# A change to a kernel

A Trainium2 kernel in raw Bass. Each change is traced through the code before it is run; then its result is given, and at the end why.

## The inputs

From the reference program:

~~~python
D_MODEL = 1024
BATCH = 1
SEQ = 2048
DEPTH = 1
DEC_BATCH = 8
DEC_SEQ = 8
PAST_LEN = 2048
PAGE_SIZE = 128
D_MIX = D_MODEL
D_A = D_MIX // 2
HEAD_DIM_A = 64
N_HEADS_A = D_A // HEAD_DIM_A
DILATED_CONFIGS = ((128, 1), (512, 4), (2048, 16))
WINDOW_MAX = 2048
ATTN_BLOCK = 128
ATTN_SCALE = HEAD_DIM_A ** -0.5
NUM_BUCKETS = 32
REL_MAX_DIST = 2048
D_B = D_MIX - D_A
N_HEADS_B = 4
HEAD_V_B = D_B // N_HEADS_B
EXPAND_B = 128
D_F = N_HEADS_B * EXPAND_B
GLA_CHUNK = 64
IN_WIDTHS = (D_A, D_A, D_A, D_A, D_F, D_F, D_B, D_B)
D_IN = sum(IN_WIDTHS)
IN_SPLITS = [int(s) for s in np.cumsum(IN_WIDTHS)[:-1]]
ALPHA = (2.0 * DEPTH) ** 0.25
BETA = (8.0 * DEPTH) ** -0.25
NORM_EPS = 1e-5
kernel_name = "hymba_dilated_hgrn2_deepnorm_step"
_drawn_inputs = setup_inputs
def setup_inputs(seed: int = 0) -> dict:
    key = jax.random.key(seed)
    ks = jax.random.split(key, 12)
    win_buf = min(WINDOW_MAX, PAST_LEN)
    x_prompt = jax.random.normal(ks[0], (BATCH, SEQ, D_MODEL), jnp.float32)
    x_sample = jax.random.normal(ks[1], (DEC_BATCH, DEC_SEQ, D_MODEL), jnp.float32)
    cache_k = jax.random.normal(ks[2], (DEPTH, DEC_BATCH, win_buf, N_HEADS_A, HEAD_DIM_A), jnp.float32)
    cache_v = jax.random.normal(ks[3], (DEPTH, DEC_BATCH, win_buf, N_HEADS_A, HEAD_DIM_A), jnp.float32) * BETA
    state_hgrn = jax.random.normal(ks[4], (DEPTH, DEC_BATCH, N_HEADS_B, EXPAND_B, HEAD_V_B), jnp.float32) * 0.5
    col_scale = jnp.ones((D_IN,), jnp.float32)
    col_scale = col_scale.at[2 * D_A:3 * D_A].set(BETA)
    col_scale = col_scale.at[4 * D_A + 2 * D_F:4 * D_A + 2 * D_F + D_B].set(BETA)
    w_in = jax.random.normal(ks[5], (DEPTH, D_MODEL, D_IN), jnp.float32) * (D_MODEL ** -0.5) * col_scale
    w_out = jax.random.normal(ks[6], (DEPTH, D_MIX, D_MODEL), jnp.float32) * (D_MIX ** -0.5) * BETA
    rel_bias = jax.random.normal(ks[7], (NUM_BUCKETS, N_HEADS_A), jnp.float32) * 0.5
    lb_param = jax.random.normal(ks[8], (DEPTH + 1, D_F), jnp.float32) * 0.5
    hgrn_norm_g = 1.0 + 0.05 * jax.random.normal(ks[9], (DEPTH, HEAD_V_B), jnp.float32)
    ln_g = 1.0 + 0.05 * jax.random.normal(ks[10], (DEPTH, D_MODEL), jnp.float32)
    ln_b = 0.02 * jax.random.normal(ks[11], (DEPTH, D_MODEL), jnp.float32)
    return {"x_prompt": x_prompt, "x_sample": x_sample, "cache_k": cache_k, "cache_v": cache_v,
            "state_hgrn": state_hgrn, "w_in": w_in, "w_out": w_out, "rel_bias": rel_bias,
            "lb_param": lb_param, "hgrn_norm_g": hgrn_norm_g, "ln_g": ln_g, "ln_b": ln_b}
def setup_inputs(seed=0):
    import zlib
    import numpy as np
    out = dict(_drawn_inputs(seed))
    spreads = {}
    factors = {'rel_bias': 8.0, 'hgrn_norm_g': 4.879, 'ln_b': 2.835}
    for name, (base, spread) in spreads.items():
        noise = np.random.default_rng([zlib.crc32(name.encode()), seed]).standard_normal(out[name].shape)
        drawn = base * np.exp(spread * noise) if base else spread * noise
        out[name] = __import__('jax').numpy.asarray(drawn.astype(out[name].dtype))
    for name, factor in factors.items():
        out[name] = (out[name] * factor).astype(out[name].dtype)
    return out
~~~

## The kernel

This version passes the check below. Parts that the changes do not touch are left out, as marked.

~~~python
from contextlib import ExitStack
import numpy as np
import concourse.bass as bass
from concourse import mybir
F32 = mybir.dt.float32
F32R = mybir.dt.float32r
I32 = mybir.dt.int32
ALU = mybir.AluOpType
ACT = mybir.ActivationFunctionType
AX = mybir.AxisListType.X
P = 128
D = 1024
KD = D // P
T = 2048
NB, NT = 8, 8
TS = NB * NT
TT = T + TS
HA, DA = 8, 64
WA = HA * DA
NG = HA // 2
HB, DB = 4, 128
WB = HB * DB
WIN = 2048
DILS = (1, 4, 16)
NC = len(DILS)
# ... lines 26 to 34 left out
OW = DA + 2
# ... lines 36 to 44 left out
def shape_constants():
# ... lines 46 to 71 left out
    ss, st = np.arange(TS)[:, None], np.arange(TS)[None]
# ... lines 73 to 80 left out
    def sb(name, shape, dt=F32):
        return ctx.enter_context(nc.sbuf_tensor(name, shape, dt))
    def ps(name, shape):
        return ctx.enter_context(nc.psum_tensor(name, shape, F32))
    def sem(name):
        return ctx.enter_context(nc.semaphore(name))
# ... lines 87 to 91 left out
def shift_window(eng, win, n, copied):
    b, (keys, old_keys, values, old_values) = n // 2, win
    if n % 2:
        half = WIN // 2
# ... lines 96 to 105 left out
        sb, ps, sem = region(ctx, nc)
# ... lines 107 to 196 left out
def project_natural(nc, a, projT, projN, kwin_p, vwin_p, kwin_s, vwin_s, rep_p, rep_d, o_b, attn_s, state_out,
                    spare, w_landed, x_landed, first):
    NTL = T // P + 1
    NPASS, H = 2, 512
    NGR = 2 * NTL * NPASS
    FAR = WIN - 512
    NL, NH = WROWS * NT, (WIN - FAR) // 2
# ... lines 204 to 224 left out
    with nc.cleanup_on_exit(), ExitStack() as ctx:
        sb, ps, _ = region(ctx, nc)
        sem = nc.alloc_semaphore
# ... lines 228 to 239 left out
            sem(f"s_{n}") for n in ("landed", "v_landed", "stored", "chain", "bounded", "exped"))
        fk_done, q1_done, widened, a_done, a_kept = (sem(f"s_{n}") for n in ("fk_done", "q1_done", "widened", "a_done", "a_kept"))
        qem_done, khn_done, khm_done, ho_out = (sem(f"s_{n}") for n in ("qem_done", "khn_done", "khm_done", "o_out"))
        kt_done, ds_done, s_done, ho_done, mems = (sem(f"s_{n}") for n in ("t_done", "ds_done", "s_done", "o_done", "mems"))
# ... lines 244 to 246 left out
        e_done, r_done, t_done, pt_done, pv_done, o_done = (
# ... lines 248 to 260 left out
        sb, _, _ = region(ctx, nc)
# ... lines 262 to 269 left out
        mn, nm, den = sb("d_mn", [P, 4]), sb("d_nm", [P, 1]), sb("d_den", [P, 1])
# ... lines 271 to 276 left out
        with nc.Block() as block:
            @block.sync
            def _(sp):
# ... lines 280 to 288 left out
                def store(j):
                    n, u, t, c = rows(j), j % 2, tile_of(j) * P, j // NTL * 2 * H
                    sp.wait_ge(evacuated, 2 * j + 2)
                    sp.dma_start(projN[t:t + n, c:c + 2 * H], stage[0:n, u]).then_inc(stage_free[u], 16)
# ... lines 293 to 298 left out
                def store_attention(s):
                    sp.wait_ge(o_done, s + 1)
                    for h in range(HA):
                        r, c = Q * (h // 2) + NT * (h % 2), DA * (h % 2)
                        sp.dma_start(attn_s[s * NT:(s + 1) * NT, h * DA:(h + 1) * DA],
                                     out[r:r + NT, s % 2, c:c + DA]).then_inc(out_free[s % 2], 16)
# ... lines 305 to 343 left out
                for u in range(2):
                    sp.wait_ge(stage_free[u], 16 * NTL)
                    sp.wait_ge(out_free[u], 16 * HA * NB // 2)
            @block.gpsimd
            def _(pool):
# ... lines 349 to 371 left out
                pool.wait_ge(stage_free[0], 16 * (NTL // 2 + 1))
                pool.wait_ge(stage_free[1], 16 * (NTL // 2))
# ... lines 374 to 380 left out
            def _(dve):
                tt = nc.vector.tensor_tensor
                def split_x(j):
# ... lines 384 to 389 left out
                    tt(xlo[:, u, :, 0:n], xraw[:, u, :, 0:n], xhi[:, u, :, 0:n].bitcast(F32), ALU.subtract).then_inc(x_split, 1)
                def split_w(r, k):
                    c = slice(r % 2 * H, (r % 2 + 1) * H)
                    dve.wait_ge(w_hi, KD * r + k + 1)
                    tt(wlo[:, k, c], wraw[:, k], whi[:, k, c].bitcast(F32), ALU.subtract).then_inc(w_split, 1)
                def keep(n):
                    dve.wait_ge(a_done, n + 1)
# ... lines 397 to 401 left out
                    nc.vector.copy_predicated(at[:], m.unsqueeze(1).to_broadcast([TS, HB, TS]), a_ps[n % 2]).then_inc(a_kept, 1)
                def bounds():
                    dve.wait_ge(h_landed, 16 * 7)
                    tt(lbs_[:, 0], lbp[:, 0], lbp[:, 1], ALU.max).then_inc(chain, 1)
                    dve.wait_ge(chain, 1)
                    tt(lbp[:], lbp[:], lbs_[:, 0:1].to_broadcast([P, 2, HB]), ALU.subtract).then_inc(chain, 1)
                    dve.wait_ge(exped, 1)
                    tt(lbs_[:, 0], lbp[:, 0], lbp[:, 1], ALU.add).then_inc(chain, 1)
# ... lines 410 to 412 left out
                    tt(lbs_[:, 1], lbp[:, 0], lbs_[:, 0], ALU.mult).then_inc(chain, 1)
                    dve.wait_ge(chain, 5)
                    nc.vector.tensor_scalar(lbs_[:, 2], lbs_[:, 1], -1.0, 1.0, ALU.mult, ALU.add).then_inc(chain, 1)
                    dve.wait_ge(chain, 6)
                    nc.vector.tensor_scalar(lbs_[:, 3], lbs_[:, 2], -1.0, None, ALU.mult).then_inc(bounded, 1)
                def widen(n):
# ... lines 419 to 421 left out
                    dve.wait_ge(a_done, n + 2)
# ... lines 423 to 426 left out
                    tt(qv[:, :, 1], qv[:, :, 1], fv[:, :, 0, h - 1:h].to_broadcast([P, nb, h]), ALU.mult).then_inc(widened, 1)
                    tt(kv[:, :, 0], kv[:, :, 0], fv[:, :, 1, h - 1:h].to_broadcast([P, nb, h]), ALU.mult).then_inc(widened, 1)
                    dve.wait_ge(widened, 3 * n + 2)
                    tt(fv[:, :, 1, h - 1], fv[:, :, 1, h - 1], fv[:, :, 0, h - 1], ALU.mult).then_inc(widened, 1)
# ... lines 431 to 458 left out
                def scores(s):
                    dve.wait_ge(t_done, 2 * s)
# ... lines 461 to 463 left out
                    half, m0 = NL // 2, FAR // (2 * NT)
# ... lines 465 to 474 left out
                    nc.vector.tensor_reduce(nm[:], mn[:], AX, ALU.min).then_inc(nm_done, 1)
                def outputs(s):
# ... lines 477 to 480 left out
                    if s >= 2:
                        dve.wait_ge(out_free[s % 2], 16 * HA * (s // 2))
                    nc.vector.tensor_scalar(out[:, s % 2], o_ps, den[:], None, ALU.mult).then_inc(o_done, 1)
# ... lines 484 to 490 left out
                for n in range(NGR):
# ... lines 492 to 500 left out
                    if n in (0, 1):
                        for m in range(6 * n, min(6 * n + 6, len(parts))):
                            x, w = parts[m]
                            dve.wait_ge(b_product, m + 1)
                            nc.vector.tensor_copy(vec[:, x:x + w], bank[0:HA, m % 6, 0:w]).then_inc(b_copied, 1)
                    if n == HG - 1:
                        bounds()
                        dve.wait_ge(fk_done, 1)
                        tt(qd[:], q[:], fd[:], ALU.mult).then_inc(q1_done, 1)
# ... lines 510 to 523 left out
                    if n == FIRST - 1:
                        queries()
                        dve.wait_ge(bias_landed, 16 * HA)
# ... lines 527 to 532 left out
            def _(act):
# ... lines 534 to 544 left out
                def round_w(r, k):
                    c = slice(r % 2 * H, (r % 2 + 1) * H)
                    act.wait_ge(w_landed[k], 16 * (r + 1))
                    nc.scalar.activation(whi[:, k, c], wraw[:, k], ACT.Copy).then_inc(w_hi, 1)
                def evacuate(n):
# ... lines 550 to 554 left out
                    nc.scalar.activation(stage[0:m, u, g * H:(g + 1) * H], acc[0:m, n % 2],
                                         ACT.Copy if j < NTL else ACT.Silu).then_inc(evacuated, 1)
# ... lines 557 to 573 left out
                for n in range(NGR):
# ... lines 575 to 583 left out
                    if n == HG + NLV:
                        act.wait_ge(kt_done, 1)
                        nc.scalar.activation(khn[:], kt_ps, ACT.Copy).then_inc(khn_done, 1)
                    if n == DELTA - 1:
                        act.wait_ge(ho_done, 1)
                        nc.scalar.activation(host[:], ho_ps, ACT.Copy).then_inc(ho_out, 1)
# ... lines 590 to 601 left out
                    if c == 0:
# ... lines 603 to 605 left out
                        nc.scalar.activation(prob[:], prob[:], ACT.Exp, bias=nm[:], scale=-1.0, accum_out=den[:]).then_inc(e_done, 1)
                    if c == 2:
                        act.wait_ge(t_done, 2 * s + 1)
                        act.wait_ge(pv_done, s)
                        turn(s, True, False)
                    if c == 3:
                        act.wait_ge(t_done, 2 * s + 2)
                        turn(s, False, True)
            @block.tensor
            def _(pe):
# ... lines 616 to 629 left out
                def level(n):
# ... lines 631 to 640 left out
                    mm.then_inc(a_done, 1)
# ... lines 642 to 673 left out
                def turn(s, first, last):
                    for b in range(first, last):
                        mm = pe.transpose(t_ps[0:rows_of[b], b // 4 % 2, (b % 4) * P:(b % 4 + 1) * P], prob[:, ktiles[b]], ident[:])
                    mm.then_inc(t_done, 1)
# ... lines 678 to 690 left out
                for n in range(NGR):
                    group(n)
                    if n in (0, 1):
                        pe.wait_ge(b_landed, 32)
                        for m in range(6 * n, min(6 * n + 6, len(parts))):
# ... lines 696 to 698 left out
                            pe.matmul(bank[0:HA, m % 6, 0:w], table[:], exp_sb[:, x:x + w], start=True, stop=True).then_inc(b_product, 1)
# ... lines 700 to 726 left out
def load_segment(sp, projT, s, q, sg, landed):
    u, t0 = s % 2, s * SEG
    sp.dma_start(sg[:, u], projT[12:16, :, t0:t0 + SEG].rearrange("h p t -> p h t")).then_inc(landed[u], 16)
    sp.dma_start(q[:, u], projT[8:12, :, t0:t0 + SEG].rearrange("h p t -> p h t")).then_inc(landed[u], 16)
def hgrn_prompt(nc, projT, projN, o_b, state_out, first):
    NG2 = HB // 2
    ND = 2 * NG2
    NL = len(PLEVELS)
    NA = ND + NL * NG2
    NU = NL * NG2
    with ExitStack() as ctx:
        sb, ps, sem = region(ctx, nc)
# ... lines 739 to 751 left out
        fk_done, q1_done, a_done, upd_done, mask_done = (sem(f"h_{n}") for n in ("fk_done", "q1_done", "a_done", "upd_done", "mask_done"))
        k_upd = sem("h_k_upd")
        t_done, khn_done, ds_done, s_done, o_done, o_out = (
            sem(f"h_{n}") for n in ("t_done", "khn_done", "ds_done", "s_done", "o_done", "o_out"))
        TURN, DELTA, OUT = (0, 1, 2, 3), (4, 6, 8, 10), (5, 7, 9, 11)
        with nc.Block() as block:
            @block.sync
            def _(sp):
                def load(s):
                    u, t0 = s % 2, s * SEG
                    if s >= 2:
                        sp.wait_ge(fk_done, s - 1)
                        sp.wait_ge(q1_done, NG2 * (s - 1))
                        sp.wait_ge(a_done, NA * (s - 2) + ND)
# ... lines 766 to 787 left out
            def _(act):
                def decays(s):
                    u = s % 2
                    act.wait_ge(qk_landed[u], 32 * (s // 2 + 1))
                    if s >= 2:
                        act.wait_ge(s_done, NCK * (s - 1) + 1)
                        act.wait_ge(t_done, NCK * (s - 1))
# ... lines 795 to 800 left out
                def outputs(s):
                    u = s % 2
                    for c in range(NCK):
                        act.wait_ge(t_done, NCK * s + c + 1)
                        if s >= 2:
                            act.wait_ge(ds_done, NCK * (s - 2) + c + 1)
                        nc.scalar.activation(khn[:, u, c], t_ps[:], ACT.Copy).then_inc(khn_done, 1)
                    if s >= 2:
                        act.wait_ge(ost_free[u], 16 * (s // 2))
                    for c in range(NCK):
                        act.wait_ge(o_done, NCK * s + c + 1)
                        nc.scalar.activation(ost[:, u, c], o_ps[:, c % 2], ACT.Copy).then_inc(o_out, 1)
# ... lines 813 to 822 left out
            def _(dve):
                tt = nc.vector.tensor_tensor
# ... lines 825 to 829 left out
                def first_products(s):
# ... lines 831 to 835 left out
                    for g in range(NG2):
                        c = slice(2 * g, 2 * g + 2)
                        tt(qd[:, u, c], q[:, u, c], fd[:, u, c], ALU.mult).then_inc(q1_done, 1)
                def widen(s, n, g):
# ... lines 840 to 844 left out
                    tt(kv[:, :, 0], kv[:, :, 0], fv[:, :, 1, h - 1:h].to_broadcast([P, nb, h]), ALU.mult).then_inc(k_upd, 1)
                    dve.wait_ge(k_upd, NU * s + NG2 * n + g + 1)
                    tt(fv[:, :, 1, h - 1], fv[:, :, 1, h - 1], fv[:, :, 0, h - 1], ALU.mult).then_inc(upd_done, 1)
# ... lines 848 to 874 left out
                for s in range(NSEG):
                    first_products(s)
                    for j in range(NA):
                        dve.wait_ge(a_done, NA * s + j + 1)
# ... lines 879 to 888 left out
            def _(pe):
                def score(s, j):
# ... lines 891 to 893 left out
                    if j < ND:
# ... lines 895 to 900 left out
                        mm.then_inc(a_done, 1)
# ... lines 902 to 910 left out
                    mm.then_inc(a_done, 1)
                def turn_keys(s, c):
# ... lines 913 to 918 left out
                    mm.then_inc(t_done, 1)
# ... lines 920 to 958 left out
def attention_prompt(nc, projT, projN, rep_p, ident_d, partials):
# ... lines 960 to 983 left out
    with ExitStack() as ctx:
        sb, ps, sem = region(ctx, nc)
# ... lines 986 to 995 left out
        landed = [sem(f"a_landed{u}") for u in range(2)]
        stage_free = [sem(f"a_stage_free{w}") for w in range(2)]
        const, s_done, p_done, p_turn, e_done = (sem(f"a_{n}") for n in ("const", "s_done", "p_done", "p_turn", "e_done"))
        t_done, pt_done, pv_done, o_out = (sem(f"a_{n}") for n in ("t_done", "pt_done", "pv_done", "o_out"))
# ... lines 1000 to 1002 left out
        NLD = 6
        with nc.Block() as block:
            @block.sync
            def _(sp):
# ... lines 1007 to 1016 left out
                def load_values(g):
                    u = g % 2
                    for c, d in enumerate(DILS):
                        rows = projN[0:T, g * P:(g + 1) * P].rearrange("(j p r) d -> p r j d", p=P, r=d)
                        dst = v[:, u, c].rearrange("p (r j) d -> p r j d", r=d)
                        if c == 1:
                            for j in range(NBK // d):
                                sp.dma_start(dst[:, :, j], rows[:, :, j]).then_inc(landed[u], 16)
                        else:
                            sp.dma_start(dst[:, 0] if d == 1 else dst[:, :, 0], rows[:, 0] if d == 1 else rows[:, :, 0]
                                         ).then_inc(landed[u], 16)
# ... lines 1028 to 1033 left out
                for g in range(NG):
                    for c, d in enumerate(DILS):
                        w = (NC * g + c) % 2
                        sp.wait_ge(o_out, NGRP * g + NGRP // NC * (c + 1) + 2)
# ... lines 1038 to 1052 left out
                for w in range(2):
                    sp.wait_ge(stage_free[w], 16 + 64 * NC * NG // 2)
            @block.gpsimd
            def _(pool):
                def load(g, x, w):
                    for half in range(2):
                        pool.dma_start(raw[half * DA:(half + 1) * DA, w], projT[w * NG + g, x * DA:(x + 1) * DA, 0:T]
                                       ).then_inc(raw_landed[w], 16)
                def split(g, x, w):
# ... lines 1062 to 1069 left out
                    if w == 0:
                        r = slice(DA, P)
                        nc.gpsimd.tensor_tensor(hi[r], raw[r, w], hi[r].bitcast(F32), ALU.subtract).then_inc(lo_done, 1)
                    else:
                        nc.gpsimd.tensor_tensor(plain[2][:, x], raw[:, w], hi.bitcast(F32), ALU.subtract).then_inc(lo_done, 1)
# ... lines 1075 to 1098 left out
            def stage_slot(u, c):
                return (NC * u + c) % 2
            @block.vector
            def _(dve):
# ... lines 1103 to 1105 left out
                with dve.Fori(0, NG // 2) as i:
                    for n in range(2 * NU + 3):
                        if n < 2 * NU:
# ... lines 1109 to 1112 left out
                            if n % (NU // NC) == 0:
                                k = len([1 for m in range(NC * u + c) if m % 2 == w])
                                dve.wait_ge(stage_free[w], 16 + 64 * (NC * i + k))
                            dve.wait_ge(t_done, 2 * NU * i + n + 1)
                            dve.wait_ge(s_done, 2 * NU * (i + 1) + n + 1)
                            dve.sem_inc(p_turn, 1)
                            for y in range(2):
                                m = P * block_keys(c, b + y)[2]
                                ins = nc.vector.tensor_tensor_reduce(
                                    prob[:, n % 4, y, 2 * P - m:], s_ps[:, n % 3, y * 2 * P + 2 * P - m:(y + 1) * 2 * P],
                                    bias[:, u, x, c, 2 * P - m:], -SCALE, 3e38, ALU.add, ALU.min,
                                    stage[:, w, b + y, x, DA + 1:DA + 2])
                            ins.then_inc(p_done, 1)
                        if n >= 3:
# ... lines 1127 to 1130 left out
                            dve.wait_ge(t_done, 2 * NU * i + m + 5)
# ... lines 1132 to 1134 left out
            def _(act):
                with act.Fori(0, NG // 2) as i:
                    for n in range(2 * NU + 5):
                        if n < 2 * NU:
                            u, c, x, b = unit(n)
                            act.wait_ge(p_done, 2 * NU * i + n + 4)
                            for y in range(2):
                                m = P * block_keys(c, b + y)[2]
                                pr = prob[:, n % 4, y, 2 * P - m:]
                                st = stage[:, stage_slot(u, c), b + y, x]
                                ins = nc.scalar.activation(pr, pr, ACT.Exp, bias=st[:, DA + 1:DA + 2], scale=-1.0,
                                                           accum_out=st[:, DA:DA + 1])
                            ins.then_inc(e_done, 1)
                        m = n - 5
                        if m >= 0 and m % 4 == 3:
                            u, c, x, b = unit(m - 3)
                            act.wait_ge(pv_done, 2 * NU * i + m + 4)
                            nc.scalar.activation(stage[:, stage_slot(u, c), b:b + 8, x, 0:DA],
                                                 o_ps[:, (m // 4) % 2].rearrange("p (b d) -> p b d", d=DA),
                                                 ACT.Copy).then_inc(o_out, 1)
            @block.tensor
            def _(pe):
# ... lines 1157 to 1160 left out
                pe.sem_inc(t_done, 4)
                pe.sem_inc(pv_done, 3)
                pe.sem_inc(s_done, 2 * NU)
                with pe.Fori(0, NG // 2) as i:
# ... lines 1165 to 1167 left out
                    for n in range(2 * NU + 4):
# ... lines 1169 to 1183 left out
                        if 2 <= n < 2 * NU + 2:
# ... lines 1185 to 1191 left out
                            mm.then_inc(t_done, 1)
                        if n >= 4:
                            m = n - 4
                            u, c, x, b = unit(m)
                            if m % NU == 0:
                                pe.wait_ge(landed[u], 16 * NLD * (i + 1))
                            pe.wait_ge(pt_done, 2 * NU * i + m + 4)
                            if m % 4 == 0:
                                pe.wait_ge(o_out, 2 * NGRP * i + m // 4 + 1)
                            ts = tiles(c, b)
                            for a, (y, vt, _) in enumerate(ts):
                                col = (2 * (m % 4) + y) * DA
                                mm = pe.matmul(o_ps[:, (m // 4) % 2, col:col + DA], probT[:, m % 3, a],
                                               v[:, u, c, vt, x * DA:(x + 1) * DA],
                                               start=(a == 0 or ts[a - 1][0] != y),
                                               stop=(a == len(ts) - 1 or ts[a + 1][0] != y))
                            mm.then_inc(pv_done, 1)
def merge_and_project(nc, x_all, partials, attn_s, projN, o_b, w_o, norm_g, ln_g, ln_b, ident_d, y, copied):
    NTL = T // P
    H = 512
    NALL = NTL + 1
    rows_in = [P] * NTL + [TS]
    with ExitStack() as ctx:
        sb, ps, sem = region(ctx, nc)
        ident = sb("m_ident", [P, P])
        wraw = sb("m_wraw", [P, KD, D])
        whi, wlo = sb("m_whi", [P, KD, D], F32R), sb("m_wlo", [P, KD, D], F32R)
        ngt, lgb, lbb = sb("m_ngt", [DB, 1]), sb("m_lgb", [P, D]), sb("m_lbb", [P, D])
        half = sb("m_half", [P, HB])
        xt = sb("m_x", [P, 4, D])
        pt = sb("m_part", [P, 2, NC, HA, OW])
        gate, ob = sb("m_gate", [P, 2, 2, H]), sb("m_ob", [P, 2, H])
        mn, wexp, wd, dsum = sb("m_mn", [P, HA]), sb("m_wexp", [P, NC, HA]), sb("m_wd", [P, NC, HA]), sb("m_dsum", [P, HA])
        mixa = sb("m_mixa", [TS, H])
        sq, ms, rs = sb("m_sq", [P, 2, HB, DB]), sb("m_ms", [P, 2, HB]), sb("m_rs", [P, 2, HB])
# ... lines 1227 to 1233 stand in the diff
        landed, x_landed, y_free = ([sem(f"m_{n}{u}") for u in range(2)] for n in ("landed", "x_landed", "y_free"))
        w_landed = [sem(f"m_w_landed{k}") for k in range(KD)]
        sq_done, eps_done, rs_done, mn_done, d_done, wexp_done = (
# ... lines 1237 to 1244 stand in the diff
            def _(sp):
                def load(t):
                    n, u, rows = rows_in[t], t % 2, slice(t * P, t * P + rows_in[t])
                    if t == NTL:
                        sp.dma_start(mixa[0:n, :], attn_s).then_inc(landed[u], 16)
                    else:
                        sp.dma_start(pt[0:n, u], partials[:, rows, :, :].rearrange("c p h w -> p c h w")).then_inc(landed[u], 16)
                    sp.dma_start(ob[0:n, u], o_b[rows, :]).then_inc(landed[u], 16)
                    sp.dma_start(gate[0:n, u, 1], projN[rows, 3 * WA:4 * WA]).then_inc(landed[u], 16)
                    sp.dma_start(gate[0:n, u, 0], projN[rows, 2 * WA:3 * WA]).then_inc(landed[u], 16)
                def load_x(t):
                    n = rows_in[t]
                    sp.dma_start(xt[0:n, t % 4], x_all[t * P:t * P + n, :]).then_inc(x_landed[t % 2], 16)
                def store(t):
                    n = rows_in[t]
                    sp.wait_ge(y_done, t + 1)
                    sp.dma_start(y[t * P:t * P + n, :], yt[0:n, t % 2]).then_inc(y_free[t % 2], 16)
                load(0)
                sp.dma_start(ident[:], ident_d).then_inc(const, 16)
                sp.dma_start(ngt[:], norm_g.rearrange("o d -> d o")).then_inc(const, 16)
                for k in range(KD):
                    sp.dma_start(wraw[:, k], w_o[:, k, :]).then_inc(w_landed[k], 16)
                load(1)
                for dst, src in ((lgb[:], ln_g), (lbb[:], ln_b)):
                    sp.dma_start(dst, src[0:1, :].to_broadcast([P, D])).then_inc(const, 16)
                load_x(0)
                load_x(1)
                for t in range(NALL):
                    if t + 2 < NALL:
                        sp.wait_ge(mix_done, t + 1)
                        load(t + 2)
                        if t >= 2:
                            sp.wait_ge(zr, t - 1)
# ... lines 1278 to 1280 left out
                store(NALL - 2)
                store(NALL - 1)
                sp.wait_ge(copied, 32 * 2 * NB)
                sp.wait_ge(y_free[0], 16 * (NTL // 2 + 1))
                sp.wait_ge(y_free[1], 16 * (NTL // 2))
            @block.scalar
            def _(act):
                def squares(t):
                    n, u = rows_in[t], t % 2
                    act.wait_ge(landed[u], 16 * NLD * (t // 2 + 1))
                    if t >= 2:
                        act.wait_ge(eps_done, t - 1)
                    for h in range(HB):
                        ins = nc.scalar.activation(sq[0:n, u, h], ob[0:n, u, h * DB:(h + 1) * DB], ACT.Square,
                                                   scale=DB ** -0.5, accum_out=ms[0:n, u, h:h + 1])
                    ins.then_inc(sq_done, 1)
                def exponentials(t):
                    act.wait_ge(d_done, t + 1)
                    nc.scalar.activation(wexp[:], wd[:], ACT.Exp).then_inc(wexp_done, 1)
                def split_weights(k):
                    act.wait_ge(w_landed[k], 16)
                    nc.scalar.activation(whi[:, k], wraw[:, k], ACT.Copy).then_inc(w_hi, 1)
                def round_mix(t):
                    n, u = rows_in[t], t % 2
                    act.wait_ge(t_done, t + 1)
                    if t >= 2:
                        act.wait_ge(z_done, t - 1)
                    if t == 0:
                        act.wait_ge(const, 16 * 4)
                    tp = t_ps[:, u].rearrange("p g (k n) -> p g k n", k=4)
# ... lines 1311 to 1316 stand in the diff
                    split_weights(k)
                round_mix(0)
                for k in range(4, KD):
                    split_weights(k)
                squares(1)
                for t in range(1, NALL):
                    if t < NTL:
# ... lines 1324 to 1330 stand in the diff
                pool.wait_ge(half_set, 1)
                def inverse_rms(t):
                    n, u = rows_in[t], t % 2
                    pool.wait_ge(sq_done, t + 1)
                    nc.gpsimd.tensor_scalar(ms[0:n, u], ms[0:n, u], EPS, None, ALU.add).then_inc(eps_done, 1)
                    pool.wait_ge(eps_done, t + 1)
# ... lines 1337 to 1380 stand in the diff
                    tt(dsum[r], wd[r, 0], wd[r, 1], ALU.add).then_inc(a_step, 1)
                    dve.wait_ge(a_step, AS * t + 2)
                    tt(dsum[r], dsum[r], wd[r, 2], ALU.add).then_inc(a_step, 1)
                    dve.wait_ge(a_step, AS * t + 3)
                    nc.vector.reciprocal(dsum[r], dsum[r]).then_inc(a_step, 1)
                    dve.wait_ge(a_step, AS * t + 4)
                    tt(wexp[r], wexp[r], dsum[r].unsqueeze(1).to_broadcast([n, NC, HA]), ALU.mult).then_inc(a_step, 1)
                    dve.wait_ge(a_step, AS * t + 5)
                    po = pt[r, u].rearrange("p c h w -> p (c h) w")[:, :, 0:DA]
                    wv = wexp[r].rearrange("p c h -> p (c h)").unsqueeze(2).to_broadcast([n, NC * HA, DA])
                    tt(po, po, wv, ALU.mult).then_inc(a_step, 1)
                    dve.wait_ge(a_step, AS * t + 6)
# ... lines 1393 to 1401 stand in the diff
                    dve.wait_ge(x_landed[w], 16 * (t // 2 + 1))
                    dve.wait_ge(z_done, t + 1)
                    for g in range(2):
                        c = slice(g * H, (g + 1) * H)
                        ins = stt(z[r, c], xt[r, t % 4, c], ALPHA, z_ps[r, w, g], ALU.mult, ALU.add)
                    ins.then_inc(zr, 1)
                    dve.wait_ge(zr, t + 1)
                    for g in range(2):
                        ins = nc.vector.bn_stats(st[r, g], z[r, g * H:(g + 1) * H])
                    ins.then_inc(bn_done, 1)
                    dve.wait_ge(bn_done, t + 1)
                    nc.vector.bn_aggr(mv[r], st[r].rearrange("p a b -> p (a b)")).then_inc(mv_done, 1)
                    dve.wait_ge(mv_done, t + 1)
                    if t >= 1:
                        dve.wait_ge(rstd_done, t)
                    nc.vector.tensor_scalar(vr[r], mv[r, 1:2], EPS, None, ALU.add).then_inc(vr_done, 1)
                def normalise(t):
                    n, w = rows_in[t], t % 2
                    r = slice(0, n)
                    if t >= 2:
                        dve.wait_ge(y_free[w], 16 * (t // 2))
# ... lines 1423 to 1431 stand in the diff
                    if t >= 2:
                        dve.wait_ge(z_done, t - 1)
                    tp = t_ps[:, u].rearrange("p g (k n) -> p g k n", k=4)
                    tt(mlo[:, u, 0:4, 0:n], tp[:, 0, :, 0:n], mhi[:, u, 0:4, 0:n].bitcast(F32), ALU.subtract)
                    stt(mlo[:, u, 4:8, 0:n], tp[:, 1, :, 0:n], ngt[:, 0:1], mhi[:, u, 4:8, 0:n].bitcast(F32),
                        ALU.mult, ALU.subtract).then_inc(mlo_done, 1)
                combine(0)
                rest_of_mix(0)
                for k in range(KD):
                    dve.wait_ge(w_hi, k + 1)
                    tt(wlo[:, k], wraw[:, k], whi[:, k].bitcast(F32), ALU.subtract).then_inc(w_lo, 1)
# ... lines 1443 to 1449 stand in the diff
                for t in (NALL - 2, NALL - 1):
                    residual(t)
                    normalise(t)
            @block.tensor
            def _(pe):
                def transposes(t):
                    n, u = rows_in[t], t % 2
                    pe.wait_ge(mix_done, t + 1)
                    if t >= 2:
                        pe.wait_ge(mlo_done, t - 1)
                    for k in range(KD):
                        mm = pe.transpose(t_ps[:, u, k // 4, (k % 4) * P:(k % 4) * P + n], mix[0:n, u, k * P:(k + 1) * P],
                                          ident[0:n, 0:n])
                    mm.then_inc(t_done, 1)
                def project(t):
                    n, w = rows_in[t], t % 2
                    pe.wait_ge(mlo_done, t + 1)
                    if t >= 2:
                        pe.wait_ge(zr, t - 1)
                    for k in range(KD):
                        if t == 0:
                            pe.wait_ge(w_lo, k + 1)
                        for a, (m, ww) in enumerate(((mhi, whi), (mhi, wlo), (mlo, whi))):
                            for g in range(2):
                                mm = pe.matmul(z_ps[0:n, w, g], m[:, w, k, 0:n], ww[:, k, g * H:(g + 1) * H],
                                               start=(k == 0 and a == 0), stop=(k == KD - 1 and a == 2))
                    mm.then_inc(z_done, 1)
                pe.wait_ge(const, 16 * 4)
                transposes(0)
                for t in range(1, NALL):
                    transposes(t)
                    project(t - 1)
                project(NALL - 1)
def build(nc, a, o):
# ... lines 1484 to 1487 left out
    rep_p, rep_d = dram("rep_p", [P, HA, NC * LB]), dram("rep_d", [NT, HA, LD])
    o_b = dram("o_b", [TT, WB])
    attn_s = dram("attn_s", [TS, WA])
    partials = dram("partials", [NC, T, HA, OW])
    with ExitStack() as whole:
        _, _, sem = region(whole, nc)
# ... lines 1494 to 1497 left out
        with ExitStack() as ctx:
# ... lines 1499 to 1501 left out
            first["bounds"] = sb("bounds", [P, 4, HB])
            first["lmask"], first["dmask"] = sb("lmask", [P, len(PLEVELS), CH // 2], I32), sb("dmask", [P, CH], I32)
            first["ident"], first["qg"] = sb("ident3", [P, P]), sb("qg", [P, 4 * HB * SEG])
            halves = first["qg"][:].rearrange("p (a u h t) -> p a u h t", a=2, u=2, h=HB)
# ... lines 1506 to 1512 left out
def kernel(x_prompt, x_sample, cache_k, cache_v, state_hgrn, w_in, w_out, rel_bias, lb_param, hgrn_norm_g,
# ... lines 1514 to 1519 left out
    arrays = {
# ... lines 1521 to 1529 left out
        "lbT": A(lb_param).reshape(2, HB, P).transpose(2, 0, 1),
# ... lines 1531 to 1533 left out
    outs = {
        "y": [TT, D], "kwin_p": [NG, P, T], "vwin_p": [T, WA],
        "kwin_s": [NB, WA, 2, WROWS, NT], "vwin_s": [NB, WIN, WA],
        "hgrn_p": [HB, DB, DB], "hgrn_s": [NB, HB, DB, DB],
# ... lines 1538 to 1546 left out
    return (g["y"][:T].reshape(1, T, D), g["y"][T:].reshape(NB, NT, D),
            g["kwin_p"].reshape(1, 1, HA, DA, T).transpose(0, 1, 4, 2, 3), g["vwin_p"].reshape(1, 1, T, HA, DA),
            g["kwin_s"].transpose(0, 3, 2, 4, 1).reshape(1, NB, WIN, HA, DA),
            g["vwin_s"].reshape(1, NB, WIN, HA, DA),
            g["hgrn_p"].reshape(1, 1, HB, DB, DB), g["hgrn_s"].reshape(1, NB, HB, DB, DB))
~~~

## The check

Each version is built for the chip and then run in the instruction-level simulator with its race detector on. The run must end, and the outputs must be finite and agree with the reference within bounds. A version can fail by a data race, a semaphore race, a deadlock, NaN or inf, wrong values, a read of memory that it has not written, or a refusal by the build. The simulator fills memory that was never written with NaN and refuses most reads of bytes that still belong to an earlier tile. The race detector takes semaphore waits and drains, with what follows from them, as order. Queue order serves between TensorE's matmuls and transposes, except in the row-tile case below; on another engine it does not order a compute instruction's write after an earlier compute instruction's read, whatever the distance. It also counts as data races, when nothing orders them, two engines on one PSUM bank and 32-partition quadrant, reads included; two matmuls from different row tiles of one tiling mode into one bank and quadrant; and two Pool instructions in which different Q7 cores both read or both write the same 16 partitions, the cores being counted from each operand's start partition. A wait on an engine's compute instruction covers its earlier compute instructions. Most reads of SBUF or PSUM bytes last written under another tensor's name are refused, padding included.

## Change 1, to the kernel above

~~~diff
--- before.py
+++ after.py
@@ -1227,7 +1227,7 @@
         mix = sb("m_mix", [P, 2, D])
         mhi, mlo = sb("m_mhi", [P, 2, KD, P], F32R), sb("m_mlo", [P, 2, KD, P], F32R)
         z = sb("m_z", [P, D])
-        st, mv, vr, rstd = sb("m_st", [P, 2, 6]), sb("m_mv", [P, 2]), sb("m_vr", [P, 1]), sb("m_rstd", [P, 1])
+        st, mv, vr, rstd = sb("m_st", [P, 2, 6]), sb("m_mv", [P, 2]), sb("m_vr", [P, 1]), sb("m_rstd", [P, 2])
         yt = sb("m_y", [P, 2, D])
         t_ps, z_ps = ps("m_t_ps", [P, 2, 2, H]), ps("m_z_ps", [P, 2, 2, H])
         const, w_hi, w_lo, half_set = sem("m_const"), sem("m_w_hi"), sem("m_w_lo"), sem("m_half_set")
@@ -1237,8 +1237,9 @@
             sem(f"m_{n}") for n in ("sq_done", "eps_done", "rs_done", "mn_done", "d_done", "wexp_done"))
         a_step, mix_done, t_done, mhi_done, mlo_done, z_done = (
             sem(f"m_{n}") for n in ("a_step", "mix_done", "t_done", "mhi_done", "mlo_done", "z_done"))
-        zr, bn_done, mv_done, vr_done, rstd_done, yc_done, y_done = (
-            sem(f"m_{n}") for n in ("zr", "bn_done", "mv_done", "vr_done", "rstd_done", "yc_done", "y_done"))
+        zr, bn_done, mv_done, vr_done, rstd_done, yc_done, ys_done, y_done = (
+            sem(f"m_{n}") for n in ("zr", "bn_done", "mv_done", "vr_done", "rstd_done", "yc_done", "ys_done", "y_done"))
+        a_done, og_done, b_done = sem("m_a_done"), sem("m_og_done"), sem("m_b_done")
         NLD = 4
         with nc.Block() as block:
             @block.sync
@@ -1311,6 +1312,11 @@
                     nc.scalar.activation(mhi[:, u, 0:4, 0:n], tp[:, 0, :, 0:n], ACT.Copy)
                     nc.scalar.activation(mhi[:, u, 4:8, 0:n], tp[:, 1, :, 0:n], ACT.Copy,
                                          scale=ngt[:, 0:1]).then_inc(mhi_done, 1)
+                def scale_y(t):
+                    n, w = rows_in[t], t % 2
+                    act.wait_ge(yc_done, t + 1)
+                    act.wait_ge(rstd_done, t + 1)
+                    nc.scalar.activation(yt[0:n, w], yt[0:n, w], ACT.Copy, scale=rstd[0:n, w:w + 1]).then_inc(ys_done, 1)
                 squares(0)
                 exponentials(0)
                 for k in range(4):
@@ -1324,7 +1330,11 @@
                         exponentials(t)
                     if t + 1 < NALL:
                         squares(t + 1)
+                    if t >= 3:
+                        scale_y(t - 3)
                     round_mix(t)
+                for t in range(NALL - 3, NALL):
+                    scale_y(t)
             @block.gpsimd
             def _(pool):
                 nc.gpsimd.memset(half[:], -0.5).then_inc(half_set, 1)
@@ -1337,44 +1347,62 @@
                     if t >= 2:
                         pool.wait_ge(mix_done, t - 1)
                     nc.gpsimd.tensor_tensor(rs[0:n, u], ms[0:n, u], half[0:n], ALU.pow).then_inc(rs_done, 1)
+                def recurrent_part(t):
+                    n, u = rows_in[t], t % 2
+                    pool.wait_ge(landed[u], 16 * NLD * (t // 2 + 1))
+                    if t >= 2:
+                        pool.wait_ge(t_done, t - 1)
+                    b = mix[0:n, u, H:2 * H]
+                    nc.gpsimd.tensor_tensor(b, ob[0:n, u], gate[0:n, u, 1], ALU.mult).then_inc(og_done, 1)
+                    pool.wait_ge(og_done, t + 1)
+                    pool.wait_ge(rs_done, t + 1)
+                    bh = b.rearrange("p (h d) -> p h d", h=HB)
+                    nc.gpsimd.tensor_tensor(bh, bh, rs[0:n, u].unsqueeze(2).to_broadcast([n, HB, DB]), ALU.mult).then_inc(b_done, 1)
+                def attention_part(t):
+                    n, u = rows_in[t], t % 2
+                    a = mix[0:n, u, 0:H]
+                    if t < NTL:
+                        pool.wait_ge(a_done, t + 1)
+                    pool.wait_ge(b_done, t + 1)
+                    nc.gpsimd.tensor_tensor(a, a if t < NTL else mixa[0:n], gate[0:n, u, 0], ALU.mult).then_inc(mix_done, 1)
                 def inverse_deviation(t):
-                    n = rows_in[t]
+                    n, w = rows_in[t], t % 2
                     pool.wait_ge(vr_done, t + 1)
-                    nc.gpsimd.tensor_tensor(rstd[0:n], vr[0:n], half[0:n, 0:1], ALU.pow).then_inc(rstd_done, 1)
+                    if t >= 2:
+                        pool.wait_ge(ys_done, t - 1)
+                    nc.gpsimd.tensor_tensor(rstd[0:n, w:w + 1], vr[0:n], half[0:n, 0:1], ALU.pow).then_inc(rstd_done, 1)
+                def add_bias(t):
+                    n, w = rows_in[t], t % 2
+                    pool.wait_ge(ys_done, t + 1)
+                    nc.gpsimd.tensor_tensor(yt[0:n, w], yt[0:n, w], lbb[0:n], ALU.add).then_inc(y_done, 1)
                 inverse_rms(0)
-                inverse_rms(1)
-                for t in range(2, NALL):
-                    inverse_rms(t)
-                    inverse_deviation(t - 2)
-                inverse_deviation(NALL - 2)
-                inverse_deviation(NALL - 1)
+                for t in range(NALL + 3):
+                    if t + 1 < NALL:
+                        inverse_rms(t + 1)
+                    if t < NALL:
+                        recurrent_part(t)
+                        attention_part(t)
+                    if t >= 3:
+                        add_bias(t - 3)
+                    if 2 <= t < NALL + 2:
+                        inverse_deviation(t - 2)
             @block.vector
             def _(dve):
                 tt, stt = nc.vector.tensor_tensor, nc.vector.scalar_tensor_tensor
-                AS = 8
+                AS = 7
                 def combine(t):
                     n, u = rows_in[t], t % 2
                     r = slice(0, n)
-                    sample = t == NTL
                     dve.wait_ge(landed[u], 16 * NLD * (t // 2 + 1))
-                    if not sample:
-                        nmx = pt[r, u, :, :, DA + 1]
-                        tt(mn[r], nmx[:, 0], nmx[:, 1], ALU.min).then_inc(mn_done, 1)
-                        dve.wait_ge(mn_done, 2 * t + 1)
-                        tt(mn[r], mn[r], nmx[:, 2], ALU.min).then_inc(mn_done, 1)
-                        dve.wait_ge(mn_done, 2 * t + 2)
-                        tt(wd[r], mn[r].unsqueeze(1).to_broadcast([n, NC, HA]), nmx, ALU.subtract).then_inc(d_done, 1)
-                    dve.wait_ge(rs_done, t + 1)
+                    nmx = pt[r, u, :, :, DA + 1]
+                    tt(mn[r], nmx[:, 0], nmx[:, 1], ALU.min).then_inc(mn_done, 1)
+                    dve.wait_ge(mn_done, 2 * t + 1)
+                    tt(mn[r], mn[r], nmx[:, 2], ALU.min).then_inc(mn_done, 1)
+                    dve.wait_ge(mn_done, 2 * t + 2)
+                    tt(wd[r], mn[r].unsqueeze(1).to_broadcast([n, NC, HA]), nmx, ALU.subtract).then_inc(d_done, 1)
                     if t >= 2:
                         dve.wait_ge(t_done, t - 1)
-                    for h in range(HB):
-                        c = slice(h * DB, (h + 1) * DB)
-                        last = stt(mix[r, u, H + h * DB:H + (h + 1) * DB], ob[r, u, c], rs[r, u, h:h + 1], gate[r, u, 1, c],
-                                   ALU.mult, ALU.mult)
                     a = mix[r, u, 0:H]
-                    if sample:
-                        tt(a, mixa[r], gate[r, u, 0], ALU.mult).then_inc(mix_done, 1)
-                        return
                     dve.wait_ge(wexp_done, t + 1)
                     tt(wd[r], wexp[r], pt[r, u, :, :, DA], ALU.mult).then_inc(a_step, 1)
                     dve.wait_ge(a_step, AS * t + 1)
@@ -1393,9 +1421,7 @@
                     av = a.rearrange("p (h d) -> p h d", h=HA)
                     tt(av, pt[r, u, 0, :, 0:DA], pt[r, u, 1, :, 0:DA], ALU.add).then_inc(a_step, 1)
                     dve.wait_ge(a_step, AS * t + 7)
-                    tt(av, av, pt[r, u, 2, :, 0:DA], ALU.add).then_inc(a_step, 1)
-                    dve.wait_ge(a_step, AS * t + 8)
-                    tt(a, a, gate[r, u, 0], ALU.mult).then_inc(mix_done, 1)
+                    tt(av, av, pt[r, u, 2, :, 0:DA], ALU.add).then_inc(a_done, 1)
                 def residual(t):
                     n, w = rows_in[t], t % 2
                     r = slice(0, n)
@@ -1423,9 +1449,6 @@
                     if t == 0:
                         dve.wait_ge(const, 16 * 4)
                     stt(yt[r, w], z[r], mv[r, 0:1], lgb[r], ALU.subtract, ALU.mult).then_inc(yc_done, 1)
-                    dve.wait_ge(yc_done, t + 1)
-                    dve.wait_ge(rstd_done, t + 1)
-                    stt(yt[r, w], yt[r, w], rstd[r], lbb[r], ALU.mult, ALU.add).then_inc(y_done, 1)
                 def rest_of_mix(t):
                     n, u = rows_in[t], t % 2
                     dve.wait_ge(mhi_done, t + 1)
@@ -1443,7 +1466,8 @@
                 combine(1)
                 rest_of_mix(1)
                 for t in range(2, NALL):
-                    combine(t)
+                    if t < NTL:
+                        combine(t)
                     residual(t - 2)
                     rest_of_mix(t)
                     normalise(t - 2)
~~~

### Trace

1. Hunks in order.
 - `rstd` grows from [P, 1] to [P, 2], 4 bytes more per partition.
 - New semaphores are `ys_done`, `a_done`, `og_done` and `b_done`.
 - ACT gains `scale_y(t)`, in place on `yt[0:n, w]`, called for t-3 inside the loop (t >= 3) and for the last three tiles after it.
 - Pool gains `recurrent_part`, `attention_part` and `add_bias`. `inverse_deviation` now writes column w, and the Pool loop is rebuilt over NALL + 3 trips.
 - DVE's `combine` loses the recurrent products, the gate product, the sample branch and the `rs_done` wait. `AS` becomes 7, and its last add increments `a_done`.
 - `normalise` loses its second `stt` and the waits on `yc_done` and `rstd_done`.
 - The DVE loop calls `combine(t)` only for t < NTL.
 - `mix_done` and `y_done` now come from Pool.

2. Sizes: T = 2048, so NTL = 16 and NALL = 17. Tile 16 has 64 rows. The `rstd` growth is trivial.

3. Operand legality. The new Pool instructions touch `mix`, `ob`, `gate`, `rs`, `mixa`, `yt` and `lbb`, all made with `sb(...)`. The Trainium skill states that GpSimd cannot touch PSUM, and none of these is PSUM. Every new Pool operand starts at partition 0, so core k keeps to its own 16 partitions. `scale_y` passes a [n, 1] `scale`, the same form as the existing `scale=ngt[:, 0:1]`. These hold.

4. Does Pool read `lbb` before it lands? `add_bias(0)` waits `ys_done` >= 1, which follows `scale_y(0)`, which waits `yc_done` >= 1. That increment comes after DVE's `dve.wait_ge(const, 16 * 4)`. The four const loads are ident, ngt, lgb and lbb, 64 in all, so the chain covers `lbb`.

5. Counting `a_step`: with `AS = 7`, `combine` makes the `wd` product (1), two dsum adds (2, 3), the reciprocal (4), the `wexp` product (5), the `po` product (6) and the first `av` add (7). The waits run up to `AS * t + 7`, so tile t+1 starts at 7(t+1). The count agrees.

6. `rstd` slots: `inverse_deviation(t)` waits `ys_done` >= t-1, meaning `scale_y(t-2)` has finished reading that column. `vr` is rewritten only after `rstd_done` >= t. Both are ordered.

7. Start-up on each queue, since `mix_done` has moved to Pool. Can the first trip proceed?
 - Pool: `pool.wait_ge(half_set, 1)` passes, then `inverse_rms(0)` waits `sq_done` >= 1. Then comes loop trip t = 0: `if t + 1 < NALL: inverse_rms(t + 1)` is `inverse_rms(1)`, whose `pool.wait_ge(sq_done, t + 1)` needs `sq_done` >= 2. Only after it come `recurrent_part(0)` and `attention_part(0)`.
 - ACT: `squares(0)` makes `sq_done` = 1 (one increment per call, on the last head). Then come `exponentials(0)`, `split_weights` for k = 0..3, `round_mix(0)`, `split_weights` for k = 4..7, and only then `squares(1)`.
 - `round_mix(0)` begins with `act.wait_ge(t_done, t + 1)`, that is `t_done` >= 1.
 - PE: `transposes(0)` is the first to increment `t_done`, and it starts with `pe.wait_ge(mix_done, t + 1)`, that is `mix_done` >= 1.
 - `mix_done` has one remaining producer, the product in `attention_part(t)`. Both DVE increments were deleted.

8. Closing that circle: Pool at `inverse_rms(1)` needs `squares(1)`. ACT reaches `squares(1)` only past `round_mix(0)`, which needs `transposes(0)`, which needs `mix_done` = 1, which needs `attention_part(0)`, queued on Pool behind `inverse_rms(1)`. Final values are `sq_done` = 1 against 2, `mix_done` = 0 against 1 and `t_done` = 0 against 1.

9. Is there another source? `sq_done` is incremented only in `squares`, called for 0, then 1, then t + 1 from t = 1. The added `scale_y` calls lie later. ACT cannot skip ahead, because its queue is strict FIFO and the wait stands before `squares(1)`. The other engines add nothing: DVE finishes `combine(0)` (its `wexp_done` comes from `exponentials(0)`) and stops in `rest_of_mix(0)` on `mhi_done` >= 1. SP stops at `mix_done` >= 1 after its initial loads. The old order survived because DVE's `combine(0)` needed only `rs_done` >= 1, and `inverse_rms(1)` could block Pool without holding `mix_done`.

10. Would later trips cycle too? At t = 3, `inverse_rms(4)` needs `squares(4)`, which ACT issues before `scale_y(0)` and `round_mix(3)`, so it does not depend on `attention_part(3)`. `add_bias(0)` needs `scale_y(0)`, which needs `normalise(0)` from DVE's trip 2. The steady state runs, so the fault is in the first trip alone.

11. One further place, the reuse of `z`. The deleted `dve.wait_ge(yc_done, t + 1)` also ordered `normalise`'s read of `z` before the next `residual` overwrites it. For middle trips, `combine`'s `mn_done` waits on later DVE instructions cover that read. In the tail, `normalise(15)` is followed directly by `residual(16)`, whose waits are `x_landed[0]` and `z_done` >= 17. `project(16)` leads back only to `mlo_done` 17 (`rest_of_mix(16)`, issued before `normalise(14)`) and `zr` >= 15. The load of x tile 16 is issued inside the SP loop, while the store of tile 15, the only SP wait that could cover that read, comes after the loop. Neither covers the read, so the write of `z` would be an unordered write after read. That lies at the end of a phase whose first tile cannot complete.

12. Weighing: the wait cycle of steps 7 to 9 is certain on every schedule and stands at the first tile. The `z` hazard comes many tiles later and is never reached. The expected result is that ACT, Pool, PE, DVE and SP stop in the merge phase, waiting on each other for ever.

Verdict before the run: it deadlocks (chance of passing: 2 in 100).

### Result

The version deadlocked.

~~~text
DeadlockException: Deadlock detected!
simulate(): machine quiescent with 52 timeline(s) still parked — deadlock:
  core 0 I-10136: parked on SemWait { wait: SyncWait { sync_type: semaphore, id: 190, ant_name: Some("m_mix_done"), wait_mode: sem_ge_imm, wait_value: Some(1), wait_reg: None }, receive_overhead_ns: 0 }
  core 0 I-10293: parked on SemWait { wait: SyncWait { sync_type: semaphore, id: 191, ant_name: Some("m_t_done"), wait_mode: sem_ge_imm, wait_value: Some(1), wait_reg: None }, receive_overhead_ns: 4 }
  core 0 I-10552: parked on SemWait { wait: SyncWait { sync_type: semaphore, id: 183, ant_name: Some("m_sq_done"), wait_mode: sem_ge_imm, wait_value: Some(2), wait_reg: None }, receive_overhead_ns: 35 }
  core 0 I-10888: parked on SemWait { wait: SyncWait { sync_type: semaphore, id: 192, ant_name: Some("m_mhi_done"), wait_mode: sem_ge_imm, wait_value: Some(1), wait_reg: None }, receive_overhead_ns: 7 }
[cut]
~~~

## Trying a fix

Steps 7 and 8 found it: Pool's `m_sq_done` wait for 2 holds back `m_mix_done` 1, hence `m_t_done` 1 and `m_mhi_done` 1; the rest is cut. `inverse_rms(t + 1)` must follow `attention_part(t)`. Step 11's `z` hazard also needs a `yc_done` wait, before `residual(14)` and `residual(15)` too.

~~~diff
--- before.py
+++ after.py
@@ -1378,9 +1378,9 @@
                 inverse_rms(0)
                 for t in range(NALL + 3):
-                    if t + 1 < NALL:
-                        inverse_rms(t + 1)
                     if t < NALL:
                         recurrent_part(t)
                         attention_part(t)
+                    if t + 1 < NALL:
+                        inverse_rms(t + 1)
                     if t >= 3:
                         add_bias(t - 3)
@@ -1426,4 +1426,6 @@
                     n, w = rows_in[t], t % 2
                     r = slice(0, n)
+                    if t >= 1:
+                        dve.wait_ge(yc_done, t)
                     dve.wait_ge(x_landed[w], 16 * (t // 2 + 1))
                     dve.wait_ge(z_done, t + 1)
~~~

`attention_part(0)` now needs only `rs_done` 1 and `a_done` 1, so `round_mix(0)` and `squares(1)` can follow. Later trips wait only on earlier ones or on work queued ahead. The new `yc_done` wait asks for `normalise(t - 1)`, always earlier on DVE, and orders the reads of `z` and `mv` before their rewrite. No semaphore count or buffer grows. The remaining risk lies in the left-out lines of the SP loop, likely its store order. Chance of passing: 88 in 100.

The patched version passed the check.

The pass confirms that the cycle is gone and that the merge ends; the patched version was not run on a chip. The reorder cures the fault. "must follow" is too strong: only trip 0 needs it (step 10), so Pool gives up its early `inverse_rms` elsewhere. The SP risk was a guess at left-out lines. The `yc_done` wait was not tested alone.

## Why change 1 failed

The rule comes from the code: an engine's stream stops at its first unmet wait, so the product that lets a wait pass must not stand behind that wait. Before the change, `mix_done` came from DVE, whose `combine(0)` did not stand behind Pool's early `inverse_rms(1)`. A chip would hang too: the Trainium skill's page on debugging hangs lists unsatisfiable semaphore waits as a cause (not run).

The trace in hindsight. The forecast was right, and steps 7 to 9 decided it. The message shows the thresholds; the counts reached follow from the code. Step 9's "needed only" is too strong: the old `combine(0)` also waited for `wexp_done` >= 1, from `exponentials(0)` on ACT; of Pool's work it needed only `rs_done` >= 1. Step 11 named a second fault, the overwrite of `z` without the deleted `yc_done` wait, but only at `residual(16)`. Trip 16 calls no `combine`, so `residual(14)` lacked cover as well, and so did `residual(15)`, which in the tail directly follows `normalise(14)`. The patched version orders all three with `dve.wait_ge(yc_done, t)`. The deadlocked run never reached them, so the race itself was not shown by a run.

To carry over. When work that produces a semaphore moves to another engine's queue, list the waits that stand ahead of it there, on the first trip and on later ones, and follow each back to check that none depends on a count which that work has yet to make.
